# A change to a kernel

A Trainium2 kernel in Tile. Each change is traced through the code before it is run; then its result is given, and at the end why.

## The inputs

From the reference program:

~~~python
D_MODEL = 1024
BATCH = 1
SEQ = 512
DEPTH = 2
N_EVEN = (DEPTH + 1) // 2
N_ODD = DEPTH // 2
D_FF = 2816
EPS = 1e-6
RWKV_HEADS = 8
RWKV_HD = 64
RWKV_DIM = RWKV_HEADS * RWKV_HD
LORA_W = 64
LORA_A = 64
LORA_G = 128
RWKV_COLS = 3 * RWKV_DIM + LORA_W + LORA_A + LORA_G
RWKV_SPLITS = (RWKV_DIM, 2 * RWKV_DIM, 3 * RWKV_DIM, 3 * RWKV_DIM + LORA_W, 3 * RWKV_DIM + LORA_W + LORA_A)
LNX_EPS = 64e-5
MOBA_HEADS = 8
MOBA_HD = 64
MOBA_DIM = MOBA_HEADS * MOBA_HD
MOBA_BLOCK = 256
MOBA_TOPK = 3
Q_CHUNK = 16
MOBA_COLS = 3 * MOBA_DIM
EVEN_IN = RWKV_COLS + MOBA_COLS
EVEN_MIX = RWKV_DIM + MOBA_DIM
HG_HEADS = 8
HG_DK = 128
HG_DV = 128
HG_FDIM = HG_HEADS * HG_DK
HG_VDIM = HG_HEADS * HG_DV
HG_CHUNK = 64
ODD_IN = 2 * HG_FDIM + 2 * HG_VDIM
kernel_name = 'hybrid_rwkv7_moba_hgrn2_macaron'
_drawn_inputs = setup_inputs
def setup_inputs(seed: int = 0) -> dict:
    key = jax.random.key(seed)
    ks = jax.random.split(key, 32)
    f32 = jnp.float32
    nrm = lambda k, shape, scale: scale * jax.random.normal(k, shape, f32)
    D, F = D_MODEL, D_FF
    return {
        'x': jax.random.normal(ks[0], (BATCH, SEQ, D), f32),
        'norm_g': 1.0 + nrm(ks[1], (DEPTH, 3, D), 0.02),
        'ffn1_wg': nrm(ks[2], (DEPTH, D, F), D ** -0.5),
        'ffn1_wu': nrm(ks[3], (DEPTH, D, F), D ** -0.5),
        'ffn1_wd': nrm(ks[4], (DEPTH, F, D), F ** -0.5),
        'ffn2_wg': nrm(ks[5], (DEPTH, D, F), D ** -0.5),
        'ffn2_wu': nrm(ks[6], (DEPTH, D, F), D ** -0.5),
        'ffn2_wd': nrm(ks[7], (DEPTH, F, D), F ** -0.5),
        'ev_w_in': nrm(ks[8], (N_EVEN, D, EVEN_IN), D ** -0.5),
        'ev_w_out': nrm(ks[9], (N_EVEN, EVEN_MIX, D), EVEN_MIX ** -0.5),
        'rw_mu': jax.random.uniform(ks[10], (N_EVEN, RWKV_COLS), f32),
        'rw_w0': jax.random.uniform(ks[11], (N_EVEN, RWKV_DIM), f32, -5.0, 1.0),
        'rw_w2': nrm(ks[12], (N_EVEN, LORA_W, RWKV_DIM), 0.1),
        'rw_a0': nrm(ks[13], (N_EVEN, RWKV_DIM), 0.1),
        'rw_a2': nrm(ks[14], (N_EVEN, LORA_A, RWKV_DIM), LORA_A ** -0.5),
        'rw_g2': nrm(ks[15], (N_EVEN, LORA_G, RWKV_DIM), LORA_G ** -0.5),
        'rw_k_k': 0.85 + nrm(ks[16], (N_EVEN, RWKV_DIM), 0.05),
        'rw_k_a': 1.0 + nrm(ks[17], (N_EVEN, RWKV_DIM), 0.05),
        'rw_r_k': nrm(ks[18], (N_EVEN, RWKV_HEADS, RWKV_HD), 0.1),
        'rw_lnx_w': 1.0 + nrm(ks[19], (N_EVEN, RWKV_DIM), 0.02),
        'rw_lnx_b': nrm(ks[20], (N_EVEN, RWKV_DIM), 0.02),
        'od_w_in': nrm(ks[21], (N_ODD, D, ODD_IN), D ** -0.5),
        'od_w_out': nrm(ks[22], (N_ODD, HG_VDIM, D), HG_VDIM ** -0.5),
        'hg_norm_w': 1.0 + nrm(ks[23], (N_ODD, HG_VDIM), 0.02),
        'hg_lb_logits': nrm(ks[24], (DEPTH, HG_FDIM), 0.1),
        'final_g': 1.0 + nrm(ks[25], (D,), 0.02),
    }
def setup_inputs(seed=0):
    import zlib
    import numpy as np
    out = dict(_drawn_inputs(seed))
    spreads = {}
    factors = {'rw_a0': 3.291,
     'rw_k_k': 3.554,
     'rw_lnx_w': 5.854,
     'rw_lnx_b': 4.09,
     'hg_norm_w': 6.941,
     'final_g': 2.805}
    for name, (base, spread) in spreads.items():
        noise = np.random.default_rng([zlib.crc32(name.encode()), seed]).standard_normal(out[name].shape)
        drawn = base * np.exp(spread * noise) if base else spread * noise
        out[name] = __import__('jax').numpy.asarray(drawn.astype(out[name].dtype))
    for name, factor in factors.items():
        out[name] = (out[name] * factor).astype(out[name].dtype)
    return out
~~~

## The kernel

This version passes the check below. Parts that the changes do not touch are left out, as marked.

~~~python
from contextlib import ExitStack
import numpy as np
import concourse.bass as bass
import concourse.tile as tile
from concourse import mybir
F32 = mybir.dt.float32
F32R = mybir.dt.float32r
I32 = mybir.dt.int32
U8 = mybir.dt.uint8
AF = mybir.ActivationFunctionType
ALU = mybir.AluOpType
AX = mybir.AxisListType
PSUM = bass.MemoryType.PSUM
D = 1024
S = 512
KT = 8
FT = 22
N = 256
GRP = ((0, 4), (4, 8), (8, 12), (12, 16), (16, 19), (19, 22))
EXPM05 = 0.6065306597126334
EPS = 1e-6
LNX_EPS = 64e-5
AHEAD = 2
LOADS = 2
TICK = 2
BACK = 3.0
PAR = {}
_c = 0
for _n, _w in (("norm_g", 48), ("final_g", 8), ("rw_mu", 14), ("rw_w0", 4), ("rw_a0", 4),
               ("rw_k_k", 4), ("rw_k_a", 4), ("rw_r_k", 4), ("rw_lnx_w", 4), ("rw_lnx_b", 4),
               ("hg_norm_w", 8), ("hg_lb_logits", 16)):
    PAR[_n] = _c
    _c += _w
NPAR = _c
RLEV = (1, 2, 4, 8, 16, 32)
HLEV = (1, 2, 4, 8, 16, 32, 64)
CST = {}
_c = 0
for _n, _w in (("ident", 128), ("id64", 64), ("blk", 128), ("gmask", 128), ("reset", 128), ("dist", 512),
               ("sel", 2), ("ones", 1), ("qs", 4)):
    CST[_n] = (_c, _w)
    _c += _w
NCST = _c
NMR, NMH = 2 * len(RLEV), len(HLEV)
NMSK = NMR * 64 + NMH * 128
def _consts():
    p = np.arange(128)[:, None]
    c = np.arange(128)[None, :]
    c64 = c[:, :64]
    j = np.arange(512)[None, :] - 384
    s, t = p % 64, c % 64
    v = {"ident": p == c, "id64": s == c64, "blk": (p // 64) == (c // 64),
         "gmask": np.where(c < 64, s < t, s <= t), "reset": np.broadcast_to((c % 64) != 0, (128, 128)),
         "dist": np.where(p - j >= 0, p - j, 1e34), "sel": (p // 64) == np.arange(2)[None, :],
         "ones": p >= 0, "qs": -(2.0 ** (2 * np.arange(4)[None, :] + p // 64 + 1)) / 8}
    z = np.concatenate([np.asarray(v[n], np.float32) for n in CST], 1)
    m = []
    for b in RLEV:
        m.append(((s // (2 * b)) == (c64 // (2 * b))) & ((s // b) % 2 == 1) & ((c64 // b) % 2 == 0))
    for b in RLEV:
        m.append(((s // (2 * b)) == (c64 // (2 * b))) & ((s // b) % 2 == 0) & ((c64 // b) % 2 == 1))
    for b in HLEV:
        m.append(((p // (2 * b)) == (c // (2 * b))) & ((p // b) % 2 == 0) & ((c // b) % 2 == 1))
    return z, np.concatenate([np.asarray(x, np.float32) for x in m], 1)
class Clock:
    def __init__(self):
        self.free = {"pe": 0.0, "dve": 0.0, "act": 0.0, "pool": 0.0}
        self.chain, self.last = 0.0, None
    def start(self, t):
        self.chain, self.last = t, None
    def op(self, eng, cost):
        t = max(self.free[eng], self.chain + (0.0 if eng == self.last else 0.15))
        self.free[eng] = self.chain = t + cost
        self.last = eng
def _size(ap):
    n = 1
    for x in ap.shape[1:]:
        n *= x
    return n
class Eng:
    def __init__(self, eng, name, clock):
        self.eng, self.name, self.clock = eng, name, clock
    def __getattr__(self, attr):
        f = getattr(self.eng, attr)
        name, clock = self.name, self.clock
        def call(*args, **kw):
            n = _size(args[0])
            if name == "pe":
                w, x = args[1], args[2]
                m = _size(w)
                if kw.get("is_transpose") or attr == "transpose":
                    cost = 0.109
                elif w.dtype == F32R:
                    cost = max(_size(x) / 2400, 0.00084 * m) + 0.002
                else:
                    cost = 2 * max(2 * _size(x) / 2400, 0.00084 * m)
            elif name == "dve":
                r = {"reciprocal": 6.4, "tensor_copy": 0.6, "tensor_scalar": 0.7, "memset": 1.0}.get(attr, 1.045)
                cost = 0.065 + n * r / 1000
            elif name == "act":
                cost = 0.1 + n * 0.85 / 1000
            else:
                cost = 0.1 + n * 2.2 / 1000
            clock.op(name, cost)
            return f(*args, **kw)
        return call
class Task:
    def __init__(self, name, gen, deps, clock):
        self.name, self.gen, self.deps, self.ready, self.done = name, gen, deps, clock, False
class Stream:
    pass
class K:
    def __init__(self, tc, ctx, a):
        self.tc, self.a = tc, a
        nc = self.nc = tc.nc
        self.clk = Clock()
        self.pe = Eng(nc.tensor, "pe", self.clk)
        self.v = Eng(nc.vector, "dve", self.clk)
        self.s = Eng(nc.scalar, "act", self.clk)
        self.g = Eng(nc.gpsimd, "pool", self.clk)
        self.mm = self.pe.matmul
        self.n = 0
        self.tasks, self.named, self.marks = [], {}, {}
        self.pending = None
        self.ticks = 0
        self.cp = ctx.enter_context(tc.tile_pool(name="const", bufs=1))
        self.wp = ctx.enter_context(tc.tile_pool(name="wts", bufs=1))
        self.hp = ctx.enter_context(tc.tile_pool(name="act", bufs=1))
        self.ppm = ctx.enter_context(tc.tile_pool(name="pmm", bufs=3, space=PSUM))
        self.ppx = ctx.enter_context(tc.tile_pool(name="pmx", bufs=5, space=PSUM))
        self.st = []
        for i in range(2):
            st = Stream()
            st.i = i
            st.x = self.t(self.cp, [128, KT, N], F32, f"x{i}", 1)
            st.acc = None
            st.hready = 0.0
            self.st.append(st)
        self.par = self.t(self.cp, [128, NPAR], F32, "par", 1)
        self.cst = self.t(self.cp, [128, NCST], F32, "cst", 1)
        self.msk = self.t(self.cp, [128, NMSK], U8, "msk", 1)
        for i in range(4):
            nc.sync.dma_start(self.st[0].x[:, 2 * i:2 * i + 2], a["x"][0][:, 2 * i:2 * i + 2])
        nc.sync.dma_start(self.par, a["par"])
        nc.sync.dma_start(self.cst, a["cst"])
        self.ident, self.id64, self.blk = self.c("ident"), self.c("id64"), self.c("blk")
        self.gmask, self.sel, self.ones = self.c("gmask"), self.c("sel"), self.c("ones")
    def late_consts(self):
        nc = self.nc
        nc.sync.dma_start(self.st[1].x, self.a["x"][1])
        for i in range(0, NMSK, 1024):
            n = min(1024, NMSK - i)
            m = self.t(self.wp, [128, n], F32, "wr", 1 + LOADS)
            nc.sync.dma_start(m, self.a["msk"][:, i:i + n])
            nc.gpsimd.tensor_copy(self.msk[:, i:i + n], m)
    def t(self, pool, shape, dtype, tag, bufs):
        self.n += 1
        return pool.tile(shape, dtype, tag=tag, name=f"{tag}_{self.n}", bufs=bufs)
    def bank(self, *shape):
        return self.t(self.ppx, [128, *shape], F32, "b", 5)
    def mbank(self, *shape):
        return self.t(self.ppm, [128, *shape], F32, "m", 3)
    def c(self, name):
        o, w = CST[name]
        return self.cst[:, o:o + w]
    def p(self, name, i, n=1):
        o = PAR[name] + i
        return self.par[:, o:o + n]
    def rmask(self, i):
        return self.msk[:, i * 64:i * 64 + 64].unsqueeze(1).to_broadcast([128, 4, 64])
    def hmask(self, i):
        o = NMR * 64 + i * 128
        return self.msk[:, o:o + 128].unsqueeze(1).to_broadcast([128, 4, 128])
    def spawn(self, name, gen, deps=()):
        t = Task(name, gen, [self.named[d] for d in deps], 0.0)
        self.named[name] = t
        self.tasks.append(t)
        return t
    def step(self, t):
        self.clk.start(t.ready)
        try:
            next(t.gen)
            t.ready = self.clk.chain
        except StopIteration:
            t.ready = self.clk.chain
            t.done = True
            self.tasks.remove(t)
    def eligible(self):
        r = []
        for t in self.tasks:
            if all(d.done for d in t.deps):
                if t.deps:
                    t.ready = max([t.ready] + [d.ready for d in t.deps])
                    t.deps = []
                r.append(t)
        return r
    def fill(self, until, most=1):
        clk = self.clk
        while most:
            most -= 1
            now = max(clk.free["pe"], until)
            if clk.free["dve"] > now + BACK or clk.free["act"] > now + BACK:
                return
            for t in self.eligible():
                if t.ready <= now:
                    self.step(t)
                    break
            else:
                return
    def need(self, name):
        t = self.named[name]
        while not t.done:
            r = self.eligible()
            assert r, (name, [x.name for x in self.tasks])
            self.step(min(r, key=lambda x: x.ready))
    def flush(self, between=None):
        gen, t = self.pending or (None, 0.0)
        self.pending = None
        while gen:
            self.clk.start(t)
            gen = next(gen, True) is None and gen
            t = self.clk.chain
            if between:
                between()
                between = None
        if between:
            between()
    def run(self, jobs):
        units = [j for j in jobs if j[0] == "job"]
        raws, ws = [], []
        def load(n):
            while len(raws) < min(n, len(units)):
                _, src, shape, _, _ = units[len(raws)]
                raw = self.t(self.wp, [128, *shape], F32, "wr", 1 + LOADS)
                self.nc.sync.dma_start(raw, src)
                raws.append(raw)
        def split_hi(n):
            load(n + 1 + LOADS)
            hi = self.t(self.wp, list(raws[n].shape), F32R, "wh", AHEAD + 1)
            self.clk.start(0.0)
            self.s.copy(hi, raws[n])
            return hi, self.clk.chain
        def split_lo(n, hi, t):
            self.clk.start(t)
            raw = raws[n]
            raws[n] = None
            lo = self.t(self.wp, list(raw.shape), F32R, "wl", AHEAD + 1)
            self.v.tensor_tensor(lo, raw, hi.bitcast(F32), op=ALU.subtract)
            ws.append((hi, lo, self.clk.chain))
        for i in range(min(AHEAD, len(units))):
            split_lo(i, *split_hi(i))
        ui = 0
        for j in jobs:
            if j[0] == "job":
                n = ui + AHEAD
                if n < len(units):
                    h = split_hi(n)
                    self.flush(lambda: split_lo(n, *h))
                else:
                    self.flush()
                hi, lo, t = ws[ui]
                ws[ui] = None
                ui += 1
                t = max(t, j[4]())
                self.fill(t)
                self.clk.start(t)
                ev = j[3]((hi, lo))
                if ev:
                    self.pending = ev(), self.clk.chain
            elif j[0] == "call":
                self.flush()
                j[1]()
            elif j[0] == "need":
                self.need(j[1])
        self.flush()
    def split(self, hi, lo, src):
        self.s.copy(hi, src)
        self.v.tensor_tensor(lo, src, hi.bitcast(F32), op=ALU.subtract)
    def mm3(self, out, w, x, first, last):
        self.mm(out, w[0], x[0], start=first, stop=False)
        self.mm(out, w[0], x[1], start=False, stop=False)
        self.mm(out, w[1], x[0], start=False, stop=last)
        self.ticks += 1
        if self.ticks % TICK == 0:
            c = self.clk.chain, self.clk.last
            self.fill(0.0)
            self.clk.chain, self.clk.last = c
    def rsqrt(self, x, w, tag="rqy"):
        v = self.v
        i = self.t(self.hp, [128, w], I32, "rqi", 4)
        y = self.t(self.hp, [128, w], F32, tag, 4)
        z = self.t(self.hp, [128, w], F32, "rqz", 4)
        v.tensor_single_scalar(i, x.bitcast(I32), 1, op=ALU.logical_shift_right)
        v.tensor_scalar(y.bitcast(I32), i, -1.0, float(0x5f3759df), op0=ALU.mult, op1=ALU.add)
        for _ in range(3):
            v.tensor_tensor(z, x, y, op=ALU.mult)
            v.scalar_tensor_tensor(z, z, -0.5, y, op0=ALU.mult, op1=ALU.mult)
            v.scalar_tensor_tensor(y, z, 1.5, y, op0=ALU.add, op1=ALU.mult)
        return y
    def squares(self, st, i):
        q = self.t(self.hp, [128, 2, N], F32, "tmp", 2)
        self.s.activation(q, st.x[:, 2 * i:2 * i + 2], AF.Square)
        if i == 0:
            st.acc = self.t(self.hp, [128, N], F32, "acc", 2)
            self.v.tensor_tensor(st.acc, q[:, 0], q[:, 1], op=ALU.add)
        else:
            for j in range(2):
                self.v.tensor_tensor(st.acc, st.acc, q[:, j], op=ALU.add)
    def planes(self, st):
        return tuple(self.t(self.hp, [128, KT, N], F32R, f"{n}{st.i}", 1) for n in ("hh", "hl"))
    def scaled(self, st, gi, i):
        if i == 0:
            st.h = self.planes(st)
        for k in (2 * i, 2 * i + 1):
            g = self.p("norm_g", gi * 8 + k)
            self.s.activation(st.h[0][:, k], st.x[:, k], AF.Copy, scale=g)
            self.v.scalar_tensor_tensor(st.h[1][:, k], st.x[:, k], g, st.h[0][:, k].bitcast(F32),
                                        op0=ALU.mult, op1=ALU.subtract)
        if i < 2:
            st.hready = self.clk.chain
    def rstd(self, st):
        ss = self.bank(2)
        for j in range(2):
            self.mm(ss[:, j:j + 1], st.acc[:, j * 128:(j + 1) * 128], self.ones, start=True, stop=True)
        ms = self.t(self.hp, [128, 2], F32, "ms2", 2)
        self.v.tensor_scalar(ms, ss, 1.0 / D, EPS, op0=ALU.mult, op1=ALU.add)
        st.r = self.rsqrt(ms, 2, f"r{st.i}")
        yield
        bc = self.bank(2, 128)
        for j in range(2):
            self.mm(bc[:, j], st.r[:, j:j + 1].to_broadcast([128, 128]), self.ident, start=True, stop=True)
        st.bc = self.t(self.hp, [128, N], F32, f"bc{st.i}", 1)
        self.s.copy(st.bc, bc.rearrange("p a b -> p (a b)"))
    def norm(self, st, name, last=False):
        def go():
            t = self.clk.chain
            self.spawn(name, self.final(st) if last else self.rstd(st)).ready = t
        return [("call", go)]
    def bc2(self, st):
        return st.bc.unsqueeze(1).to_broadcast([128, 2, N])
    def first(self, st):
        for i in range(4):
            self.scaled(st, 0, i)
            self.squares(st, i)
            yield
        yield from self.rstd(st)
    def final(self, st):
        yield from self.rstd(st)
        for i in range(4):
            f = self.t(self.hp, [128, 2, N], F32, "tmp", 2)
            for k in range(2):
                self.v.scalar_tensor_tensor(f[:, k], st.x[:, 2 * i + k], self.p("final_g", 2 * i + k), st.bc,
                                            op0=ALU.mult, op1=ALU.mult)
            self.nc.sync.dma_start(self.a["out"][st.i][:, 2 * i:2 * i + 2], f)
    def ffn(self, st, l, which, norm, nxt, then):
        a = self.a
        jobs = []
        gu, wd = a[f"f{which}gu"][l], a[f"f{which}d"][l]
        env = {}
        def gate(f):
            def go(w):
                env["o"] = o = self.mbank(2, N)
                for k in range(KT):
                    self.mm3(o[:, 0], (w[0][:, k], w[1][:, k]), (st.h[0][:, k], st.h[1][:, k]), k == 0, k == KT - 1)
            return go
        def up(f):
            def go(w):
                o = env["o"]
                for k in range(KT):
                    self.mm3(o[:, 1], (w[0][:, k], w[1][:, k]), (st.h[0][:, k], st.h[1][:, k]), k == 0, k == KT - 1)
                def ev():
                    self.v.tensor_tensor(o, o, self.bc2(st), op=ALU.mult)
                    u = self.t(self.hp, [128, N], F32, "tu", 2)
                    self.s.activation(u, o[:, 0], AF.Tanh, scale=0.5)
                    yield
                    self.v.scalar_tensor_tensor(u, u, 1.0, o[:, 0], op0=ALU.add, op1=ALU.mult)
                    self.v.scalar_tensor_tensor(u, u, 0.5, o[:, 1], op0=ALU.mult, op1=ALU.mult)
                    hl = env[f] = (self.t(self.hp, [128, N], F32R, "ah", 6), self.t(self.hp, [128, N], F32R, "al", 6))
                    self.split(*hl, u)
                return ev
            return go
        def down(i, f0, f1):
            def go(w):
                m = f1 - f0
                o = self.mbank(2, N)
                for d in range(2):
                    for j in range(m):
                        self.mm3(o[:, d], (w[0][:, d, j], w[1][:, d, j]), env[f0 + j], j == 0, j == m - 1)
                def ev():
                    xs = st.x[:, 2 * i:2 * i + 2]
                    self.v.scalar_tensor_tensor(xs, o, 0.5, xs, op0=ALU.mult, op1=ALU.add)
                    yield
                    if f1 == FT:
                        if nxt is not None:
                            self.scaled(st, nxt, i)
                        self.squares(st, i)
                return ev
            return go
        def hr():
            return st.hready
        def r0():
            return 0.0
        def gus(f):
            for s, fn in ((0, gate), (1, up)):
                jobs.append(("job", gu[f, s].rearrange("p (k c) -> p k c", k=KT), (KT, 128), fn(f), hr))
                if f == 0 and s == 1:
                    jobs.append(("need", norm))
        nf = 0
        for gi, (f0, f1) in enumerate(GRP):
            upto = FT if gi >= len(GRP) - 2 else f1 + 1
            while nf < upto:
                gus(nf)
                nf += 1
            m = f1 - f0
            for i in range(4):
                src = wd[i][:, 2 * f0 * 128:2 * f1 * 128].rearrange("p (d k c) -> p d k c", d=2, k=m)
                jobs.append(("job", src, (2, m, 128), down(i, f0, f1), r0))
        return jobs + self.norm(st, then, nxt is None)
    def out_proj(self, st, wo, need, nxt, then):
        jobs = [("need", need)]
        env = {}
        def go(d):
            def f(w):
# ... lines 424 to 430 left out
                def ev():
                    xs = st.x[:, d - 1:d + 1]
                    self.v.tensor_tensor(xs, o, xs, op=ALU.add)
                    yield
                    self.squares(st, d // 2)
                return ev
            return f
        for d in range(KT):
            jobs.append(("job", wo[d].rearrange("p (k c) -> p k c", k=KT), (KT, 128), go(d), lambda: 0.0))
        jobs.append(("call", lambda: [self.scaled(st, nxt, i) for i in range(4)]))
        return jobs + self.norm(st, then)
    def block(self, st, w, o):
        for k in range(KT):
            self.mm3(o, (w[0][:, k], w[1][:, k]), (st.h[0][:, k], st.h[1][:, k]), k == 0, k == KT - 1)
    def rows(self, st, srcs, evac):
        jobs = []
# ... lines 447 to 456 left out
                def ev():
                    for j in range(2):
                        evac(j, env["o"][j])
                        yield
                return ev if u == 3 else None
            return f
        for u in range(4):
            jobs.append(("job", srcs[u].rearrange("p (k c) -> p k c", k=2), (2, 512), go(u), lambda: st.hready))
        return jobs
    def setup0(self, pool):
        v, nc = self.v, self.nc
        a = self.a
        self.wa2 = self.t(pool, [128, 512], F32, "wa2", 1)
        nc.sync.dma_start(self.wa2, a["wa2"])
        self.g2 = self.t(pool, [128, 512], F32, "g2", 1)
        nc.sync.dma_start(self.g2, a["g2"])
        d = self.t(pool, [128, 14 + 16], F32, "der0", 1)
        self.clk.start(0.0)
        v.tensor_scalar(d[:, 0:14], self.p("rw_mu", 0, 14), -1.0, 1.0, op0=ALU.mult, op1=ALU.add)
        v.tensor_single_scalar(d[:, 14:18], self.p("rw_w0", 0, 4), 0.5, op=ALU.mult)
        v.tensor_single_scalar(d[:, 18:22], self.p("rw_a0", 0, 4), 0.5, op=ALU.mult)
        v.tensor_single_scalar(d[:, 22:26], self.p("rw_k_a", 0, 4), 0.5, op=ALU.mult)
        v.tensor_single_scalar(d[:, 26:30], self.p("rw_k_a", 0, 4), -0.5, op=ALU.mult)
        self.der0 = d
        self.Kt = self.t(pool, [128, 4, S], F32, "Kt", 1)
        self.V = self.t(pool, [128, 4, 512], F32, "V", 1)
        self.S0 = self.t(pool, [128, 4, 64], F32, "S0", 2)
        self.g.memset(self.S0, 0.0)
        self.carry = self.t(pool, [128, 14], F32, "carry", 2)
        self.g.memset(self.carry, 0.0)
        self.pool = pool
    def proj0(self, st, norm):
        a, half = self.a, st.i
        env = {}
        jobs = []
        def begin():
            pool = self.pool
            st.P = {c: self.t(pool, [128, 4, N], F32, "P" + c, 1) for c in "rkv"}
            st.P["lr"] = self.t(pool, [128, N], F32, "Plr", 1)
            st.P["g"] = self.t(pool, [128, N], F32, "Pg", 1)
            st.Q = self.t(pool, [128, 4, N], F32, "Q", 1)
            env["carry"] = self.t(pool, [128, 14], F32, "carry", 2)
        def go(b):
            def f(w):
                o = self.mbank(N)
                self.block(st, w, o)
                def ev():
# ... lines 504 to 514 left out
                    elif b < 18:
                        self.v.scalar_tensor_tensor(st.Q[:, b - 14], o, self.c("qs")[:, b - 14:b - 13], st.bc,
                                                    op0=ALU.mult, op1=ALU.mult)
                    else:
# ... lines 519 to 521 left out
            return f
        jobs.append(("call", begin))
        bl = lambda bs: [("job", a["ev_in"][b].rearrange("p (k c) -> p k c", k=KT), (KT, 128), go(b),
                          lambda: st.hready) for b in bs]
        jobs += bl([12]) + [("need", norm)] + bl([13, 4, 5, 6, 7, 0, 1, 2, 3, 8, 9, 10, 11])
        def mix():
            self.carry = env["carry"]
            st.y = self.planes(st)
            self.rwkv(st)
        jobs2 = bl(range(14, 22))
        vj = self.rows(st, a["ev_v"], lambda j, o: self.s.activation(self.V[:, half * 2 + j], o, AF.Copy,
                                                                   scale=st.r[:, j:j + 1]))
        jobs += vj + jobs2
        jobs.append(("call", mix))
        jobs.append(("call", lambda: self.spawn(f"moba{half}", self.moba(st))))
        return jobs
    def moba(self, st):
        pool, v, s, mm, half = self.pool, self.v, self.s, self.mm, st.i
        for qi in range(2):
            i = half * 2 + qi
            nk = (i + 1) * 128
            o0 = CST["dist"][0]
            dist = self.cst[:, o0 + 384 - 128 * i:o0 + 512]
            for pr in range(4):
                PTs = []
                for e in range(2):
# ... lines 548 to 552 left out
                    sm = self.t(pool, [128, 4], F32, "mst", 4)
                    v.tensor_tensor_reduce(pe, sb, dist, op0=ALU.add, op1=ALU.min, scale=2.0 ** -(hd + 1),
                                           scalar=3e38, accum_out=sm[:, 0:1])
                    s.activation(pe, pe, AF.Exp, scale=-1.0, bias=sm[:, 0:1], accum_out=sm[:, 1:2])
# ... lines 557 to 560 left out
                    for j in range(i + 1):
                        self.pe.transpose(pt[:, j], pe[:, j * 128:(j + 1) * 128], self.ident)
                    ps = self.t(pool, [128, i + 1, 128], F32, "mpt", 2)
                    s.copy(ps, pt)
# ... lines 565 to 575 left out
    def rwkv(self, st):
        h = st.i
        for q in (2 * h, 2 * h + 1):
            env = {}
            c0, c1 = 2 * q, 2 * q + 1
            self.spawn(f"fe{q}", self.rw_front(st, q, env), ([f"prep{c0 - 1}"] if q else []) + ([f"tail{q - 2}"] if q > 1 else []))
            for c in (c0, c1):
                self.spawn(f"prep{c}", self.rw_prep(st, c, env),
                           [f"fe{q}"] + ([f"prep{c - 1}"] if c else []) + ([f"chain{c - 2}"] if c > 1 else []))
                self.spawn(f"inv{c}", self.rw_inv(env, c), [f"prep{c}"])
                self.spawn(f"chain{c}", self.rw_chain(env, c), [f"inv{c}"] + ([f"chain{c - 1}"] if c else []))
            self.spawn(f"tail{q}", self.rw_tail(st, q, env), [f"chain{c1}"])
    def rw_front(self, st, q, env):
        pool, v, s, mm = self.pool, self.v, self.s, self.mm
# ... lines 590 to 592 left out
        def q4(tag, bufs=1):
            return self.t(pool, [128, 4, 128], F32, tag, bufs)
        def small(out, lhs, rhs):
            for p in range(4):
                mm(out[:, p], lhs(p), rhs, start=True, stop=True)
        lr, sg = P["lr"][:, sl], P["g"][:, sl]
        s.activation(lr[0:64], lr[0:64], AF.Tanh)
        s.activation(sg, sg, AF.Tanh, scale=0.5)
        v.tensor_scalar(sg, sg, 0.5, 0.5, op0=ALU.mult, op1=ALU.add)
        env["kk"] = kk = sq = q4("kk")
# ... lines 603 to 605 left out
        zw = self.bank(4, 128)
        small(zw, lambda p: self.wa2[0:64, p * 128:(p + 1) * 128], lr[0:64])
        L = q4("L")
        for p in range(4):
            s.activation(L[:, p], zw[:, p], AF.Tanh, scale=0.5, bias=der[:, 14 + p:15 + p])
        za = self.bank(4, 128)
        small(za, lambda p: self.wa2[64:128, p * 128:(p + 1) * 128], lr[64:128])
        at = q4("at")
        for p in range(4):
            s.activation(at[:, p], za[:, p], AF.Tanh, scale=0.5, bias=der[:, 18 + p:19 + p])
        ss = self.bank(8)
        for p in range(4):
            mm(ss[:, 2 * p:2 * p + 2], sq[:, p], self.sel, start=True, stop=True)
        ms = self.t(pool, [128, 8], F32, "kms", 4)
        v.tensor_scalar(ms, ss, 1e-24, None, op0=ALU.max)
        rn = self.rsqrt(ms, 8)
        v.tensor_scalar(L, L, -0.5 * EXPM05, -0.5 * EXPM05, op0=ALU.mult, op1=ALU.add)
        for p in range(4):
            v.tensor_tensor_scan(L[:, p], self.c("reset"), L[:, p], 0.0, op0=ALU.mult, op1=ALU.add)
        yield
        bc = self.bank(4, 128)
# ... lines 627 to 643 left out
    def bcast(self, bc, rn):
        for p in range(4):
            for e in range(2):
                self.mm(bc[64 * e:64 * e + 64, p], rn[:, 2 * p + e:2 * p + e + 1].to_broadcast([128, 64]), self.ident,
                        start=True, stop=True)
    def rw_prep(self, st, c, env):
        pool, v, s, mm = self.pool, self.v, self.s, self.mm
        cs = slice((c % 4) * 64, (c % 4) * 64 + 64)
        qs = slice((c % 2) * 64, (c % 2) * 64 + 64)
        P, E1, E2, kk, b = st.P, env["E1"], env["E2"], env["kk"], env["b"]
        ci = c % 2
        z = env[ci] = {}
        def p4(tag, w=64, bufs=1):
            return self.t(pool, [128, 4, w], F32, tag, bufs)
        AR = z["AR"] = self.t(pool, [128, 4, 2, 64], F32, "AR", 2)
        BK = self.t(pool, [128, 4, 2, 64], F32, "BK", 1)
        v.scalar_tensor_tensor(AR[:, :, 0], kk[:, :, qs], -1.0, E1[:, :, ci, 0:64], op0=ALU.mult, op1=ALU.mult)
        v.tensor_tensor(AR[:, :, 1], P["r"][:, :, cs], E1[:, :, ci, 1:65], op=ALU.mult)
        for e in range(2):
            h = slice(64 * e, 64 * e + 64)
            v.tensor_tensor(BK[h, :, e], b[h, :, qs], E2[h, :, qs], op=ALU.mult)
            v.tensor_tensor(BK[h, :, 1 - e], P["k"][h, :, cs], E2[h, :, qs], op=ALU.mult)
        z["EL"] = p4("EL", 1, 2)
        v.tensor_copy(z["EL"], E1[:, :, ci, 64:65])
        yield
        vb = self.bank(4, 128)
        for p in range(4):
            self.pe.transpose(vb[0:64, p], P["v"][:, p, cs], self.ident)
        SV = z["SV"] = [p4(f"SV{e}", 64, 2) for e in range(2)]
        s.copy(SV[0][64:128], vb[0:64, :, 0:64])
# ... lines 674 to 676 left out
        for e in range(2):
# ... lines 678 to 681 left out
            for G, i in ((Ga, 0), (Gr, 1)):
                v.tensor_tensor(G[:, e], gb[:, :, i],
                                self.gmask[:, i * 64:i * 64 + 64].unsqueeze(1).to_broadcast([128, 4, 64]),
                                op=ALU.mult)
        tb = self.bank(4, 128)
        for p in range(4):
            self.pe.transpose(tb[:, p], BK[:, p], self.ident)
        BKt = z["BKt"] = p4("BKt", 128, 2)
        s.copy(BKt, tb)
        X, Xt = z["X"], z["Xt"] = p4("X", 64, 2), p4("Xt", 64, 2)
        idb = self.id64.unsqueeze(1).to_broadcast([128, 4, 64])
        s.copy(X, idb)
        s.copy(Xt, idb)
# ... lines 695 to 702 left out
        for p in range(4):
            for e in range(2):
                h = slice(64 * e, 64 * e + 64)
                mm(ab[h, p], Ga[h, e, p], self.id64[h], start=True, stop=True)
        v.copy_predicated(X, self.rmask(0), ab)
        for e in range(2):
            h = slice(64 * e, 64 * e + 64)
            v.copy_predicated(Xt[h], self.rmask(len(RLEV))[h], Ga[h, e])
    def rw_inv(self, env, c):
        pool, v, s, mm = self.pool, self.v, self.s, self.mm
# ... lines 713 to 715 left out
        for lv in range(1, len(RLEV)):
# ... lines 717 to 719 left out
            Z = self.t(pool, [128, 4, 64], F32, "Z", 2)
# ... lines 721 to 723 left out
            for p, e, h in he:
                mm(wt[h, p], Z[h, p], Xt[h, p], start=True, stop=True)
            if lv < len(RLEV) - 1:
                wb = self.bank(4, 64)
                for p, e, h in he:
                    mm(wb[h, p], Xt[h, p], Z[h, p], start=True, stop=True)
                v.copy_predicated(X, self.rmask(lv), wb)
            v.copy_predicated(Xt, self.rmask(len(RLEV) + lv), wt)
            yield
    def rw_chain(self, env, c):
# ... lines 734 to 741 left out
        U = self.t(pool, [128, 4, 64], F32, "U", 1)
# ... lines 743 to 765 left out
    def rw_tail(self, st, q, env):
        pool, v, s, mm = self.pool, self.v, self.s, self.mm
        yq = env["yq"]
        P = st.P
        sl = slice((q % 2) * 128, (q % 2) * 128 + 128)
        mb = self.bank(4, 128)
        mm(mb, self.blk, yq, start=True, stop=True)
        v.scalar_tensor_tensor(yq, mb, -1.0 / 64, yq, op0=ALU.mult, op1=ALU.add)
        sq, rk = P["r"][:, :, sl], P["k"][:, :, sl]
# ... lines 775 to 779 left out
        for p in range(4):
            mm(ss[:, 2 * p:2 * p + 2], sq[:, p], self.sel, start=True, stop=True)
        ms = self.t(pool, [128, 8], F32, "kms", 4)
        v.tensor_scalar(ms, ss, 1.0 / 64, LNX_EPS, op0=ALU.mult, op1=ALU.add)
        rn = self.rsqrt(ms, 8)
        bb = self.bank(4, 128)
        mm(bb, self.blk, rk, start=True, stop=True)
        v.tensor_tensor(rk, bb, P["v"][:, :, sl], op=ALU.mult)
        yield
# ... lines 789 to 800 left out
    def setup1(self, pool):
# ... lines 802 to 819 left out
        self.pool = pool
    def proj1(self, st, norm):
        a = self.a
        env = {}
        jobs = []
        def begin():
            st.R = {c: self.t(self.pool, [128, 8, N], F32, "R" + c, 1) for c in "qfkg"}
            st.RV = self.t(self.pool, [128, 2, 1024], F32, "RV", 1)
        def go(b):
            def f(w):
# ... lines 830 to 836 left out
                def ev():
# ... lines 838 to 843 left out
                    if b < 16:
                        th = self.t(self.hp, [128, 2, N], F32, "tmp", 2)
                        s.activation(th, o, AF.Tanh, scale=0.5)
                        for i in range(2):
                            c = j + i
# ... lines 849 to 852 left out
                    else:
                        s.activation(R["g"][:, j:j + 2], o, AF.Tanh, scale=0.5)
                return ev
            return f
        jobs.append(("call", begin))
        bl = lambda bs: [("job", a["od_in"][b].rearrange("p (k c) -> p k c", k=KT), (KT, 128), go(b),
                          lambda: st.hready) for b in bs]
        jobs += bl([8, 9]) + [("need", norm)] + bl(list(range(10, 16)) + list(range(8)))
        def lv():
            st.y = self.planes(st)
            for q in (2 * st.i, 2 * st.i + 1):
                e = {}
                self.spawn(f"lv{q}", self.hg_levels(st, q, e), [f"lv{q - 1}"] if q % 2 else [])
                self.spawn(f"hout{q}", self.hg_out(st, q, e), [f"lv{q}"] + ([f"hout{q - 1}"] if q else []))
        for gx in range(2):
            jobs += self.rows(st, a["od_v"][gx],
                              lambda j, o, gx=gx: self.s.activation(st.RV[:, j, gx * 512:(gx + 1) * 512], o, AF.Copy,
                                                                    scale=st.r[:, j:j + 1]))
        jobs += bl(range(16, 24))
        jobs.append(("call", lv))
        return jobs
    def hg_levels(self, st, q, env):
# ... lines 875 to 880 left out
        def score(hb):
            bk = self.bank(4, 128)
            for j in range(4):
                mm(bk[:, j], kk[:, hb * 4 + j], qq[:, hb * 4 + j], start=True, stop=True)
            return bk
        for hb in range(2):
            hs = slice(hb * 4, hb * 4 + 4)
            bk = score(hb)
            v.tensor_tensor(sc[:, hs], bk, self.ident.unsqueeze(1).to_broadcast([128, 4, 128]), op=ALU.mult)
            v.tensor_tensor(qq[:, hs], qq[:, hs], ff[:, hs], op=ALU.mult)
            yield
        for i, w in enumerate(HLEV):
            nb = 128 // (2 * w)
            def halves(x, hs):
                z = x[:, hs].rearrange("p h (m s t) -> p h m s t", s=2, t=w)
                return z[:, :, :, 0], z[:, :, :, 1]
# ... lines 897 to 913 left out
    def hg_out(self, st, q, env):
# ... lines 915 to 922 left out
        for hb in range(2):
            hs = slice(hb * 4, hb * 4 + 4)
            kb = self.bank(4, 128)
            for j in range(4):
                self.pe.transpose(kb[:, j], ke[:, hb * 4 + j], self.ident)
            kt = self.t(pool, [128, 4, 128], F32, "kt", 2)
            s.copy(kt, kb)
# ... lines 930 to 933 left out
                mm(ob[:, j], H0[:, h], qe[:, h], start=False, stop=True)
            s.copy(ot[:, hs], ob)
            s.activation(sq[:, hs], ot[:, hs], AF.Square)
            yield
            nb = self.bank(4, 128)
            for j in range(4):
                h = hb * 4 + j
                mm(nb[:, j], kt[:, j], vt[:, h * 128:(h + 1) * 128], start=True, stop=True)
            v.tensor_tensor(H1[:, hs], H0[:, hs], tot[:, hs].to_broadcast([128, 4, 128]), op=ALU.mult)
            v.tensor_tensor(H1[:, hs], nb, H1[:, hs], op=ALU.add)
            yield
        self.H0 = H1
        ss = self.bank(8)
        for h in range(8):
            mm(ss[:, h:h + 1], sq[:, h], self.ones, start=True, stop=True)
        ms = self.t(pool, [128, 8], F32, "kms", 4)
        v.tensor_scalar(ms, ss, 1.0 / 128, EPS, op0=ALU.mult, op1=ALU.add)
        rn = self.rsqrt(ms, 8)
        gt = sq
        v.tensor_scalar(gt, st.R["g"][:, :, sl], 0.5, 0.5, op0=ALU.mult, op1=ALU.add)
        yield
        for hb in range(2):
            bc = self.bank(4, 128)
            for j in range(4):
                h = hb * 4 + j
                mm(bc[:, j], rn[:, h:h + 1].to_broadcast([128, 128]), self.ident, start=True, stop=True)
            for j in range(4):
                h = hb * 4 + j
                v.scalar_tensor_tensor(ot[:, h], ot[:, h], self.p("hg_norm_w", h), bc[:, j],
                                       op0=ALU.mult, op1=ALU.mult)
            hs = slice(hb * 4, hb * 4 + 4)
            v.tensor_tensor(ot[:, hs], ot[:, hs], gt[:, hs], op=ALU.mult)
            self.split(st.y[0][:, hs, sl], st.y[1][:, hs, sl], ot[:, hs])
            yield
def _cut(jobs, n):
    at = [i for i, j in enumerate(jobs) if j[0] == "job"]
    i = at[n]
    return jobs[:i], jobs[i:]
def build(tc, a):
    with ExitStack() as ctx:
        k = K(tc, ctx, a)
        ctx.enter_context(tc.manual_schedule())
        A, B = k.st
        k.spawn("nA0", k.first(A))
        k.need("nA0")
        k.late_consts()
        p0 = tc.tile_pool(name="m0", bufs=1)
        p1 = tc.tile_pool(name="m1", bufs=1)
        call = lambda f: [("call", f)]
        st = {}
        for s, n in ((A, "A"), (B, "B")):
            t1, t3 = ("tail1", "hout1") if s is A else ("tail3", "hout3")
            st[n + "1"] = k.ffn(s, 0, 1, f"n{n}0", 1, f"n{n}1")
            st[n + "p"] = k.proj0(s, f"n{n}1")
            st[n + "o"] = k.out_proj(s, a["ev_out"], t1, 2, f"n{n}2")
            st[n + "2"] = k.ffn(s, 0, 2, f"n{n}2", 3, f"n{n}3")
            st[n + "3"] = k.ffn(s, 1, 1, f"n{n}3", 4, f"n{n}4")
            st[n + "q"] = k.proj1(s, f"n{n}4")
            st[n + "u"] = k.out_proj(s, a["od_out"], t3, 5, f"n{n}5")
            st[n + "4"] = k.ffn(s, 1, 2, f"n{n}5", None, f"n{n}6")
        bpa, bpb = _cut(st["Bp"], -8)
        a4a, a4b = _cut(st["A4"], 4)
        a4b, a4c = _cut(a4b, -8)
        jobs = call(lambda: k.spawn("nB0", k.first(B))) + st["A1"]
        jobs += call(lambda: k.setup0(p0.__enter__())) + st["Ap"]
        jobs += st["B1"]
        jobs += [("need", "tail1"), ("need", "moba0")] + bpa
        jobs += st["Ao"] + bpb + st["A2"]
        jobs += st["A3"]
        jobs += [("need", "moba1")] + st["Bo"] + call(lambda: p0.__exit__(None, None, None))
        jobs += call(lambda: k.setup1(p1.__enter__())) + st["Aq"]
        jobs += st["B2"] + st["B3"]
        jobs += st["Au"] + a4a + st["Bq"]
        jobs += a4b + st["Bu"] + a4c + st["B4"]
        jobs += [("need", "nB6"), ("need", "nA6")]
        jobs += call(lambda: p1.__exit__(None, None, None))
        k.run(jobs)
def _tiles(w):
    k, c = w.shape
    return np.ascontiguousarray(w.reshape(k // 128, 128, c // 128, 128).transpose(2, 1, 0, 3)
                                .reshape(c // 128, 128, k))
def _down(w):
    t = w.reshape(FT, 128, 4, 2, 128).transpose(2, 1, 3, 0, 4)
    return np.ascontiguousarray(np.concatenate([t[:, :, :, f0:f1].reshape(4, 128, -1) for f0, f1 in GRP], 2))
def _rows(w):
    return np.ascontiguousarray(w.reshape(4, 2, 128, 512).transpose(0, 2, 1, 3).reshape(4, 128, 1024))
def _cols(v):
    return np.ascontiguousarray(v.reshape(-1, 128).T)
def prep(i):
    i = {k: np.asarray(v) for k, v in i.items()}
    o = {"x": np.ascontiguousarray(i["x"][0].reshape(2, N, KT, 128).transpose(0, 3, 2, 1))}
    for f in (1, 2):
        o[f"f{f}gu"] = np.stack([np.stack([_tiles(i[f"ffn{f}_wg"][l]), _tiles(i[f"ffn{f}_wu"][l])], 1)
                                 for l in range(2)])
        o[f"f{f}d"] = np.stack([_down(i[f"ffn{f}_wd"][l]) for l in range(2)])
    ev, od = i["ev_w_in"][0], i["od_w_in"][0]
    o["ev_in"] = _tiles(ev[:, :2816])
    o["ev_v"] = _rows(ev[:, 2816:])
    o["od_in"] = _tiles(np.concatenate([od[:, :2048], od[:, 3072:]], 1))
    o["od_v"] = np.stack([_rows(od[:, 2048:2560]), _rows(od[:, 2560:3072])])
    o["ev_out"] = _tiles(i["ev_w_out"][0])
    o["od_out"] = _tiles(i["od_w_out"][0])
    o["wa2"] = np.concatenate([i["rw_w2"][0], i["rw_a2"][0]], 0)
    o["g2"] = np.ascontiguousarray(i["rw_g2"][0])
    o["par"] = np.ascontiguousarray(np.concatenate([_cols(i[n]) for n in PAR], 1))
    o["cst"], o["msk"] = _consts()
    return o
ORDER = ("x", "f1gu", "f1d", "f2gu", "f2d", "ev_in", "ev_v", "od_in", "od_v", "ev_out", "od_out", "wa2",
         "g2", "par", "cst", "msk")
def kernel(**inputs):
    import concourse.bacc as bacc
    from concourse.bass_utils import run_bass_kernel_spmd
    h = prep(inputs)
    nc = bacc.Bacc("TRN2", target_bir_lowering=False, num_devices=1)
    a, arrays = {}, {}
    for n in ORDER:
        arrays[f"in_{n}"] = h[n]
        a[n] = nc.dram_tensor(f"in_{n}", h[n].shape, mybir.dt.from_np(h[n].dtype),
                              kind="ExternalInput").ap()
    a["out"] = nc.dram_tensor("out_t", (2, 128, KT, N), F32, kind="ExternalOutput").ap()
# ... lines 1054 to 1058 left out
~~~

## The check

Each version is built for the chip and then run in the instruction-level simulator with its race detector on. The run must end, and the outputs must be finite and agree with the reference within bounds. A version can fail by a data race, a semaphore race, a deadlock, NaN or inf, wrong values, a read of memory that it has not written, or a refusal by the build. The simulator fills memory that was never written with NaN and refuses most reads of bytes that still belong to an earlier tile. Tile gives a tile its slot at its first write; tiles of one tag take their slots in the order in which the code first writes them, while other ready work may be reordered; a deadlock over slots is found when the kernel is built.

## Change 1, to the kernel above

~~~diff
--- before.py
+++ after.py
@@ -139,20 +139,20 @@
         self.par = self.t(self.cp, [128, NPAR], F32, "par", 1)
         self.cst = self.t(self.cp, [128, NCST], F32, "cst", 1)
         self.msk = self.t(self.cp, [128, NMSK], U8, "msk", 1)
-        for i in range(4):
-            nc.sync.dma_start(self.st[0].x[:, 2 * i:2 * i + 2], a["x"][0][:, 2 * i:2 * i + 2])
+        nc.sync.dma_start(self.st[0].x[:, 0:2], a["x"][0][:, 0:2])
         nc.sync.dma_start(self.par, a["par"])
-        nc.sync.dma_start(self.cst, a["cst"])
         self.ident, self.id64, self.blk = self.c("ident"), self.c("id64"), self.c("blk")
         self.gmask, self.sel, self.ones = self.c("gmask"), self.c("sel"), self.c("ones")
-    def late_consts(self):
-        nc = self.nc
-        nc.sync.dma_start(self.st[1].x, self.a["x"][1])
-        for i in range(0, NMSK, 1024):
-            n = min(1024, NMSK - i)
-            m = self.t(self.wp, [128, n], F32, "wr", 1 + LOADS)
-            nc.sync.dma_start(m, self.a["msk"][:, i:i + n])
-            nc.gpsimd.tensor_copy(self.msk[:, i:i + n], m)
+    def loads(self):
+        nc, a = self.nc, self.a
+        nc.sync.dma_start(self.cst, a["cst"])
+        nc.sync.dma_start(self.st[1].x, a["x"][1])
+    def masks(self):
+        for i in range(0, NMSK, 512):
+            n = min(512, NMSK - i)
+            m = self.t(self.hp, [128, n], F32, "tmp", 2)
+            self.nc.sync.dma_start(m, self.a["msk"][:, i:i + n])
+            self.g.tensor_copy(self.msk[:, i:i + n], m)
     def t(self, pool, shape, dtype, tag, bufs):
         self.n += 1
         return pool.tile(shape, dtype, tag=tag, name=f"{tag}_{self.n}", bufs=bufs)
@@ -225,7 +225,7 @@
                 between = None
         if between:
             between()
-    def run(self, jobs):
+    def run(self, jobs, start):
         units = [j for j in jobs if j[0] == "job"]
         raws, ws = [], []
         def load(n):
@@ -247,6 +247,11 @@
             lo = self.t(self.wp, list(raw.shape), F32R, "wl", AHEAD + 1)
             self.v.tensor_tensor(lo, raw, hi.bitcast(F32), op=ALU.subtract)
             ws.append((hi, lo, self.clk.chain))
+        load(1)
+        for i in range(1, 4):
+            self.nc.sync.dma_start(self.st[0].x[:, 2 * i:2 * i + 2], self.a["x"][0][:, 2 * i:2 * i + 2])
+        load(1 + LOADS)
+        start()
         for i in range(min(AHEAD, len(units))):
             split_lo(i, *split_hi(i))
         ui = 0
@@ -342,8 +347,6 @@
         for i in range(4):
             self.scaled(st, 0, i)
             self.squares(st, i)
-            yield
-        yield from self.rstd(st)
     def final(self, st):
         yield from self.rstd(st)
         for i in range(4):
@@ -974,9 +977,6 @@
         k = K(tc, ctx, a)
         ctx.enter_context(tc.manual_schedule())
         A, B = k.st
-        k.spawn("nA0", k.first(A))
-        k.need("nA0")
-        k.late_consts()
         p0 = tc.tile_pool(name="m0", bufs=1)
         p1 = tc.tile_pool(name="m1", bufs=1)
         call = lambda f: [("call", f)]
@@ -994,7 +994,10 @@
         bpa, bpb = _cut(st["Bp"], -8)
         a4a, a4b = _cut(st["A4"], 4)
         a4b, a4c = _cut(a4b, -8)
-        jobs = call(lambda: k.spawn("nB0", k.first(B))) + st["A1"]
+        j0, j1 = _cut(st["A1"], 3)
+        j1, j2 = _cut(j1, 12)
+        jobs = k.norm(A, "nA0") + j0 + call(k.loads) + j1 + call(k.masks) + call(lambda: k.first(B))
+        jobs += k.norm(B, "nB0") + j2
         jobs += call(lambda: k.setup0(p0.__enter__())) + st["Ap"]
         jobs += st["B1"]
         jobs += [("need", "tail1"), ("need", "moba0")] + bpa
@@ -1007,7 +1010,7 @@
         jobs += a4b + st["Bu"] + a4c + st["B4"]
         jobs += [("need", "nB6"), ("need", "nA6")]
         jobs += call(lambda: p1.__exit__(None, None, None))
-        k.run(jobs)
+        k.run(jobs, lambda: k.first(A))
 def _tiles(w):
     k, c = w.shape
     return np.ascontiguousarray(w.reshape(k // 128, 128, c // 128, 128).transpose(2, 1, 0, 3)
~~~

### Trace

**Step 1. The hunks.**
- `K.__init__`: loads only `x[:, 0:2]` of stream 0, then `par`. The `cst` DMA leaves the constructor. The views `self.ident`, `self.ones` and the rest are still made there.
- `late_consts` is replaced. `loads()` holds the DMAs of `cst` and stream 1's `x`. `masks()` stages the masks in 512-column pieces through tag `tmp` (pool `act`, 2 slots) and no longer through `wr`.
- `run` takes `start`. It issues `load(1)`, the other three pairs of stream 0's `x`, `load(1 + LOADS)`, then `start()`.
- `first` loses its `yield` and its `yield from self.rstd(st)`, so it is a plain function.
- `build`: the spawn and need of `nA0` and the `late_consts` call go. `A1` is cut into `j0`, `j1`, `j2`, with `k.norm(A, "nA0")` placed ahead of `j0`, and `k.loads`, `k.masks`, `k.first(B)` and `k.norm(B, "nB0")` between the parts.
- `k.run(jobs, lambda: k.first(A))` passes the starter.

**Step 2. Does stream 0's input arrive before its reader?** `x[:, 0:2]` is issued in the constructor. The loop `for i in range(1, 4)` gives slices 2:4, 4:6 and 6:8. After it comes `start()`, which is `first(A)`. Its trips i = 0..3 read `x[:, 0:2]` through `x[:, 6:8]` in `scaled` and `squares`. Every DMA stands before its reader in the traced order, and Tile derives the read-after-write waits from that order. `scaled` also reads `self.p("norm_g", k)`, bytes of `par`, whose DMA stays in the constructor. No constant from `cst` is touched here, so `start()` is sound.

**Step 3. Is `first` still usable as it is called?** With no `yield` left, `k.first(A)` runs its body at the call and returns None. The callers are the `start` lambda and `call(lambda: k.first(B))`, and neither passes the result to `spawn`. `st.acc` and `st.h` are both set at i = 0, and `st.hready` is set on trips 0 and 1. The calls match the new form.

**Step 4. The `wr` slots.** The tag has 1 + 2 = 3 slots. `load(1)` writes raw 0 and `load(3)` writes raws 1 and 2. Then `split_hi(0)` calls `load(3)`, which adds nothing, and `split_lo(0)` is the last read of raw 0. `split_hi(1)` calls `load(4)`, and raw 3 takes raw 0's slot after both of its readers were issued. `split_hi(2)` calls `load(5)`, after raw 1's readers. The wait of each new load points backward only, so no cycle arises.

**Step 5. The masks.** NMR = 12 and NMH = 7, so NMSK = 768 + 896 = 1664. The pieces are 512, 512, 512 and 128 columns, at most 2048 bytes per partition, equal to the `[2, 256]` fp32 `tmp` tiles. Each piece is written by a DMA and read by a GpSimd copy, SBUF to SBUF, fp32 to uint8. That engine and dtype pair is the one used before. The mask readers are `rmask` and `hmask` in the mixing tasks, spawned by `mix` in `Ap` and later, while `masks` stands inside `A1`. The writes come first in the trace.

**Step 6. Stream 1.** `loads` issues `st[1].x`, and `first(B)` follows after `j1`. `norm(B, "nB0")` spawns the task after `first(B)`, so `st.acc` exists. `need nB0` is inside `B1`, later still. `need` looks up `self.named[name]`, which is then filled.

**Step 7. Is `cst` written before `nA0` reads it?** The list begins `k.norm(A, "nA0") + j0 + call(k.loads) + ...`. The contents of `j0` come from `_cut(st["A1"], 3)`, where `i = at[3]` is the index of the fourth entry whose kind is "job".

The head of `A1` comes from `gus(0)` and `gus(1)`:
- index 0: job, gate 0
- index 1: job, up 0
- index 2: `("need", norm)`, appended when `f == 0 and s == 1`, with norm = "nA0"
- index 3: job, gate 1
- index 4: job, up 1

So `at` = [0, 1, 3, 4, ...], `at[3]` = 4, and `j0` = gate 0, up 0, need nA0, gate 1. The call to `k.loads` follows gate 1. The need stands ahead of it.

**Step 8. What the need executes.** `norm(A, "nA0")` flushes and spawns `self.rstd(A)` with no dependencies. At the latest, `need("nA0")` steps it until `t.done`. The fill in `mm3` on every second tick can step it sooner, and that case is still before `loads`. The first segment runs

`self.mm(ss[:, j:j + 1], st.acc[:, j * 128:(j + 1) * 128], self.ones, start=True, stop=True)`

for j = 0 and 1. `self.ones` is `self.cst[:, o:o + 1]`. The second segment runs two matmuls with `self.ident`, again from `cst`. Their results go to `st.r` and to `st.bc`, which `ev` of up 0 multiplies into the gate and up sums.

**Step 9. Could another line write `cst` earlier?** The only write printed is `nc.sync.dma_start(self.cst, a["cst"])` in `loads`. The constructor's copy was removed, and the old `k.late_consts()` never held it. `start()` issues only `first(A)`. The left-out lines lie inside later builders and the kernel's wrapper, not in the constructor, `run` or this part of `build`.

**Step 10. Could Tile's dependency tracking rescue the order?** Tile records read-after-write from the traced order. Here the matmul on `self.ones` is traced while `cst` has no writer, so no wait for the later DMA can be attached; that DMA becomes a write after a read. The tile also has no slot before its first write, which makes the read one of bytes that do not yet belong to `cst`. `manual_schedule` is entered before the jobs, and nothing printed under it moves the DMA ahead. Whether the builder objects first or the simulator finds unwritten memory, the underlying fault is a read of memory never written.

**Step 11. Remaining cuts.** `_cut(j1, 12)` takes twelve further jobs, and the joined list keeps all of `A1` in order. The other `jobs` lines are unchanged. `self.clk` values affect only the order of issue.

**Step 12. Weighing.** The x loads, weight slots, masks and stream 1 close. The `cst` placement does not: the need for `nA0` sits at index 2 of `A1` and `loads` after index 3, so the ones column and the identity are read before any write on every schedule. NaN in `st.bc` would be only a consequence, and a slot complaint from the builder another face of it. The forecast is a failure by a read of never-written memory, met first at the `self.ones` matmul in `rstd(A)`.

Verdict before the run: it reads memory that it has not written, or goes out of bounds (chance of passing: 4 in 100).

### Result

The version read memory that it had not written, or went out of bounds.

~~~text
RuntimeError: Attempt to read data for sbuf tensor cst_4_73 (id: 9) accessed memory that's uninitialized
~~~

## Trying a fix

Steps 7 to 9 found this fault. The message names `cst_4_73`, the tile behind `self.ones` and `self.ident`, as uninitialized when read. `need nA0` precedes `k.loads`, and `fill` can step `nA0` during gate 0, so a repair has to write `cst` before `nA0` is spawned; stream 1's load can stay.

~~~diff
--- before.py
+++ after.py
@@ -146,5 +146,4 @@
     def loads(self):
         nc, a = self.nc, self.a
-        nc.sync.dma_start(self.cst, a["cst"])
         nc.sync.dma_start(self.st[1].x, a["x"][1])
     def masks(self):
@@ -252,4 +251,5 @@
             self.nc.sync.dma_start(self.st[0].x[:, 2 * i:2 * i + 2], self.a["x"][0][:, 2 * i:2 * i + 2])
         load(1 + LOADS)
+        self.nc.sync.dma_start(self.cst, self.a["cst"])
         start()
         for i in range(min(AHEAD, len(units))):
~~~

The `cst` write is now traced before `start()` and before the first job, so both segments of `rstd(A)` get a wait on it, however early `fill` steps them. The DMA adds no tile and no slot, and `par`, all of stream 0's `x` and three weight loads still go ahead of it. What remains is a second fault hidden so far, such as in the `tmp` or `acc` slots; both rotations point backward, so a pass is expected. Chance of passing: 92 in 100.

The patched version passed the check.

The pass confirms that with `cst` written before `start()` no unwritten read or hidden second fault remains in the checked run; the patched version was not run on a chip. The patch cures the fault. It gives up deferring all 1095 columns of `cst` past `j0`; stream 1's load keeps its later place. A `call` entry with that DMA ahead of `k.norm(A, "nA0")` would be another place to mend. The try asked for slightly too much: the write has to be traced before the first step of `nA0`, which `fill` can make during gate 0, and not before its spawn, since the spawn itself reads nothing.

## Why change 1 failed

Rule, from the code and the message: a tile's write must precede its first read in traced order, since no wait can be attached to a DMA that is traced later. Before the change, the constructor's DMA of `cst` stood ahead of `k.need("nA0")` and protected these reads.

A chip would be harmed too (not run): by the code, the matmuls multiply by whatever SBUF holds, so `st.r` and `st.bc` are wrong.

The trace in hindsight. The forecast was right. Steps 7 and 8 decided it and hold: the recount of list positions puts the need ahead of `loads`, and the need leads to the `self.ones` matmul. Step 9 ruled out another printed writer, and said where the left-out lines lie. Step 10 left open whether the builder or the simulator would object; the message reports an uninitialized read, not a slot complaint. The trace named no second fault, and the pass of the patched version showed none.

To carry over. When a constant's load is deferred into a job list that is cut by counting only some entries, write out the list with its uncounted entries, and check that nothing traced ahead of the load, whether a job, a task completed by a need or a task that `fill` steps, reads any of that constant's views.
